# A change to a kernel

A Trainium2 kernel in raw Bass. Each change is traced through the code before it is run; then its result is given, and at the end why.

## The inputs

From the reference program:

~~~python
D_MODEL = 1024
BATCH = 1
SEQ = 512
DEPTH = 1
CTX_LEN = 256
GRID_W = 64
A_HEADS = 8
A_DH = 64
A_DV = 2 * A_DH
A_WIDTH = A_HEADS * A_DV
H_HEADS = 8
H_DK = 128
H_DV = 128
H_WIDTH = H_HEADS * H_DV
CHUNK = 64
Q_BLOCK = 128
ROPE_BASE = 10000.0
EPS = 1e-6
IN_COLS = (
    ("attn_k", A_HEADS * 2 * A_DH),
    ("attn_v", A_WIDTH),
    ("hgrn_i", H_WIDTH),
    ("hgrn_f_fwd", H_HEADS * H_DK),
    ("hgrn_f_bwd", H_HEADS * H_DK),
    ("attn_q", A_HEADS * 2 * A_DH),
    ("hgrn_q", H_HEADS * H_DK),
    ("attn_z", A_WIDTH),
    ("hgrn_z", H_WIDTH),
    ("merge_gate", 2 * D_MODEL),
)
IN_WIDTH = (4 * A_HEADS * A_DH + A_WIDTH + H_WIDTH + 3 * H_HEADS * H_DK
            + A_WIDTH + H_WIDTH + 2 * D_MODEL)
kernel_name = "hybrid_diffattn_hgrn2_dit_layer"
_drawn_inputs = setup_inputs
def setup_inputs(seed: int = 0) -> dict:
    key = jax.random.key(seed)
    ks = jax.random.split(key, 24)
    D = D_MODEL
    def nrm(k, shape, s):
        return jax.random.normal(k, shape, jnp.float32) * s
    return {
        "x": nrm(ks[0], (BATCH, SEQ, D), 1.0),
        "c": nrm(ks[1], (BATCH, D), 1.0),
        "ctx": nrm(ks[2], (BATCH, CTX_LEN, D), 1.0),
        "c_ctx": nrm(ks[3], (D,), 1.0),
        "w_mod": nrm(ks[4], (DEPTH, D, 3 * D), D ** -0.5),
        "b_mod": nrm(ks[5], (DEPTH, 3 * D), 0.02),
        "norm_gain": 1.0 + nrm(ks[6], (DEPTH, D), 0.02),
        "w_in": nrm(ks[7], (DEPTH, D, IN_WIDTH), D ** -0.5),
        "q_norm_gain": 1.0 + nrm(ks[8], (DEPTH, A_DH), 0.02),
        "k_norm_gain": 1.0 + nrm(ks[9], (DEPTH, A_DH), 0.02),
        "lambda_q1": nrm(ks[10], (DEPTH, A_DH), 0.1),
        "lambda_k1": nrm(ks[11], (DEPTH, A_DH), 0.1),
        "lambda_q2": nrm(ks[12], (DEPTH, A_DH), 0.1),
        "lambda_k2": nrm(ks[13], (DEPTH, A_DH), 0.1),
        "subln_gain": 1.0 + nrm(ks[14], (DEPTH, A_DV), 0.02),
        "hgrn_lb_fwd": nrm(ks[15], (DEPTH + 1, H_HEADS * H_DK), 0.5),
        "hgrn_lb_bwd": nrm(ks[16], (DEPTH + 1, H_HEADS * H_DK), 0.5),
        "hgrn_norm_gain": 1.0 + nrm(ks[17], (DEPTH, H_DV), 0.02),
        "w_br_attn": nrm(ks[18], (DEPTH, A_WIDTH, D), A_WIDTH ** -0.5),
        "w_br_hgrn": nrm(ks[19], (DEPTH, H_WIDTH, D), H_WIDTH ** -0.5),
        "w_out": nrm(ks[20], (DEPTH, D, D), D ** -0.5),
    }
def setup_inputs(seed=0):
    import zlib
    import numpy as np
    out = dict(_drawn_inputs(seed))
    spreads = {}
    factors = {'b_mod': 3.099,
     'norm_gain': 7.153,
     'q_norm_gain': 8.0,
     'k_norm_gain': 8.0,
     'lambda_q1': 8.0,
     'lambda_q2': 4.428,
     'subln_gain': 8.0,
     'hgrn_lb_fwd': 8.0,
     'hgrn_lb_bwd': 8.0,
     'hgrn_norm_gain': 8.0}
    for name, (base, spread) in spreads.items():
        noise = np.random.default_rng([zlib.crc32(name.encode()), seed]).standard_normal(out[name].shape)
        drawn = base * np.exp(spread * noise) if base else spread * noise
        out[name] = jnp.asarray(drawn.astype(out[name].dtype))
    for name, factor in factors.items():
        out[name] = (out[name] * factor).astype(out[name].dtype)
    return out
~~~

## The kernel

This version passes the check below. Parts that the changes do not touch are left out, as marked.

~~~python
from contextlib import ExitStack
import concourse.bass as bass
from concourse import mybir
F32 = mybir.dt.float32
F32R = mybir.dt.float32r
I32 = mybir.dt.int32
ALU = mybir.AluOpType
ACT = mybir.ActivationFunctionType
AX = mybir.AxisListType
P = 128
D = 1024
KB = D // P
TC = 256
TL = 512
T = TC + TL
HEADS = 8
PAIRS = HEADS // 2
DH = 64
# ... lines 19 to 21 left out
UC = 256
# ... lines 23 to 27 left out
LAT = slice(TC, T)
CTX = slice(0, TC)
A_UNIT = 4 * PAIRS + 4
# ... lines 31 to 39 stand in the diff
    if isinstance(p, int) and p == 0:
        return s % 2, (s - 3) // 2 if s % 2 else (s - 4) // 2
    return s % 2, (5 * p - 1 + (s - 1) // 2 if s % 2 else 6 * p - 2 + s // 2)
# ... lines 43 to 56 left out
        self.eng, self.sem, self.n = eng, sem, 0
# ... lines 58 to 61 left out
def hybrid_layer(nc, a, out):
    with ExitStack() as ctx:
        block = None
        def sem(name):
            return ctx.enter_context(nc.semaphore(name))
        base = (nc.sbuf_base + 63) // 64 * 64
        at = [base]
        def place(name, shape, dt=F32, offset=None):
            size = 1
            for d in shape[1:]:
                size *= d
            size *= 4
            if offset is None:
                offset = at[0]
                at[0] += (size + 31) // 32 * 32
            return nc.alloc_sbuf_tensor_at(name, shape, dt, offset=offset)
        hTh = place("hTh", [P, KB, T], F32R)
        hTl = place("hTl", [P, KB, T], F32R)
        wraw = [place(f"wraw{i}", [P, KB, UC]) for i in range(2)]
        wh = [place(f"wh{i}", [P, KB, UC], F32R) for i in range(2)]
        wl = [place(f"wl{i}", [P, KB, UC], F32R) for i in range(2)]
        ident = place("ident", [P, P])
        gate = place("gate", [P, D])
        mhalf = place("mhalf", [P, 16])
# ... lines 86 to 92 stand in the diff
        om = place("om", [P, 2, HEADS])
        nom = place("nom", [P, 2, HEADS])
        gH = place("gH", [P, 1])
# ... lines 96 to 110 left out
        R = (at[0] + 63) // 64 * 64
        K16 = 16384
        oTH = place("oTH", [P, HEADS, TL], offset=R)
        wmod = [place(f"wmod{u}", [P, KB, UC], offset=R + k * 8192) for u, k in
                enumerate((0, 1, 5, 7, 8, 9, 10, 11))]
# ... lines 116 to 121 stand in the diff
        zh = place("zh", [P, HEADS, TL], offset=o)
        o += K16
        K_ = place("K_", [P, 2, 2, T], offset=o); o += 12288
        Q_ = place("Q_", [P, 2, 2, TL], offset=o); o += 8192
        totE = place("totE", [P, 2, 2, T], offset=o); o += 12288
        totO = place("totO", [P, 2, 2, T // 2], offset=o); o += 6144
        mixQ = place("mixQ", [P, 2, TL], offset=o); o += 4096
# ... lines 129 to 134 stand in the diff
        oTA = place("oTA", [P, HEADS, TL], offset=R + K16)
        zA = place("zA", [P, HEADS, TL], offset=R + 2 * K16)
        ga = place("ga", [P, KB, TL], offset=R + 3 * K16)
        o2 = R + 3 * K16
        qn = place("qn", [P, 10, UC], offset=o2); o2 += 10240
# ... lines 140 to 142 left out
        rtmp = place("rtmp", [P, 4, 2 * UC], offset=o2); o2 += 8192
        rtmp_lam = place("rtmp_lam", [P, 4, DH], offset=o2 - 8192)
        o2 = (o2 + 63) // 64 * 64
        VA = place("VA", [P, 6, UC], offset=o2); o2 += 6144
# ... lines 147 to 154 left out
        yHh = place("yHh", [P, KB, TL], F32R, offset=R + 4 * K16)
        yHl = place("yHl", [P, KB, TL], F32R, offset=R)
        yAh = place("yAh", [P, KB, TL], F32R, offset=R + 5 * K16)
        ysig = place("ysig", [P, KB, TL], offset=R + 5 * K16)
        yAl = place("yAl", [P, KB, TL], F32R, offset=R + K16)
        mTh = place("mTh", [P, KB, TL], F32R, offset=R + 2 * K16)
        mTl = place("mTl", [P, KB, TL], F32R, offset=R + 3 * K16)
        gh = place("gh", [P, 2, 2, TL], offset=R + 6 * K16)
        xb = place("xb", [P, 4, D], offset=R + 4 * K16)
        ytmp = place("ytmp", [P, 2, 2, UC], offset=R + 6 * K16)
        PB = [ctx.enter_context(nc.psum_tensor(f"PB{i}", [P, 512], F32)) for i in range(2)]
        PX = ctx.enter_context(nc.psum_tensor("PX", [P, 6, 512], F32))
        LV = [PX[:, i, :] for i in range(2)]
        X = [PX[:, 2:4, :].rearrange("p a b -> p (a b)"),
             PX[:, 4:6, :].rearrange("p a b -> p (a b)")]
        SB = PX[:, 0:3, :].rearrange("p a b -> p (a b)")
        WB = PX[:, 3:5, :].rearrange("p a b -> p (a b)")
        OB = PX[:, 5, :]
# ... lines 173 to 186 stand in the diff
        act_chain = sem("act_chain")
        pool_chain = sem("pool_chain")
        sig_c = sem("sig_c")
        sc_ready = sem("sc_ready")
        mod_ready = sem("mod_ready")
        mod_final = sem("mod_final")
        ssx_ready = sem("ssx_ready")
# ... lines 194 to 250 left out
        ysig_ready = sem("ysig_ready")
        yH_ready = sem("yH_ready")
        yA_ready = sem("yA_ready")
# ... lines 254 to 260 stand in the diff
        out_done = sem("out_done")
        w_in = a["w_in"][0]
        w_mod = a["w_mod"][0]
        def unit_source(n):
            def cols(m, c0):
                return m[:, c0:c0 + UC].rearrange("(k p) c -> p k c", p=P)
            if n < A_UNIT:
                p, j = divmod(n, 4)
                if n >= 4 * PAIRS:
                    return cols(w_in, COL["hgrn_z"] + UC * (n - 4 * PAIRS))
                return cols(w_in, COL[("hgrn_f", "hgrn_b", "hgrn_q", "hgrn_i")[j]] + UC * p)
            if n < M_UNIT:
                n -= A_UNIT
                p, j = divmod(n, 4)
                if n >= 4 * PAIRS:
                    return cols(w_in, COL["gate_a"] + UC * (n - 4 * PAIRS))
                return cols(w_in, COL[("attn_q", "attn_k", "attn_z", "attn_v")[j]] + UC * p)
            if n < O_UNIT:
                kind, j = M_ORDER[n - M_UNIT][:2], int(M_ORDER[n - M_UNIT][2])
                if kind == "gh":
                    return cols(w_in, COL["gate_h"] + UC * j)
                return cols(a["w_br_attn"][0] if kind == "ba" else a["w_br_hgrn"][0], UC * j)
            return cols(a["w_out"][0], UC * (n - O_UNIT))
        block = ctx.enter_context(nc.Block())
        @block.sync
        def _(sp):
            sp.dma_start(xt[:, 0:2, :], a["ctx"][0].rearrange("(t p) d -> p t d", p=P)).then_inc(x_in, 16)
            sp.dma_start(xt[:, 2:6, :], a["x"][0].rearrange("(t p) d -> p t d", p=P)).then_inc(x_in, 16)
            def mod_load(u, dst, signal):
                sp.dma_start(dst[:], w_mod[:, u * UC:(u + 1) * UC].rearrange("(k p) c -> p k c", p=P)
                             ).then_inc(signal, 16)
            def unit_load(n):
                if n >= 2:
                    sp.wait_ge(lo_ready, n - 1)
                sp.dma_start(wraw[n % 2][:], unit_source(n)).then_inc(raw_ready[n % 2], 16)
            for i, u in enumerate(MOD_ORDER):
# ... lines 297 to 311 stand in the diff
            for n in range(8):
                sp.wait_ge(o_ready, n + 1)
                u, h = divmod(n, 2)
                sp.dma_start(ov[:, 2 * h:2 * h + 2, u * UC:(u + 1) * UC],
                             xb[:, 2 * h:2 * h + 2, u * UC:(u + 1) * UC]).then_inc(out_done, 16)
            sp.wait_ge(out_done, 16 * 8)
        @block.tensor
        def _(pe):
            def mm3(dst, xh, xl, yh, yl, first, last):
                nc.tensor.matmul(dst, xh, yh, start=first, stop=False)
                nc.tensor.matmul(dst, xh, yl, start=False, stop=False)
                return nc.tensor.matmul(dst, xl, yh, start=False, stop=last)
            def feature_block(dst, s, cb, cols, ks=range(KB), yh=hTh, yl=hTl):
                c = slice(cb * P, cb * P + P)
                for k in ks:
                    last = mm3(dst, wh[s][:, k, c], wl[s][:, k, c], yh[:, k, cols], yl[:, k, cols],
                               k == 0, k == KB - 1)
                return last
            def token_tile(dst, s, t, ks=range(KB), yh=hTh, yl=hTl):
                c = slice(t * P, t * P + P)
                for k in ks:
                    last = mm3(dst, yh[:, k, c], yl[:, k, c], wh[s][:, k, :], wl[s][:, k, :],
                               k == 0, k == KB - 1)
                return last
# ... lines 336 to 358 stand in the diff
                        pe.wait_ge(diag_ready, 2 * c + h + 1)
                        if not (isinstance(c, int) and c == 0):
# ... lines 361 to 370 left out
            def h_keysT(c, u):
                h, d = divmod(u, 2)
                pe.wait_ge(levels_ready, 16 * c + 14 + h + 1)
                if u >= 2:
                    pe.wait_ge(kv_used, 4 * c + u - 1)
                elif not (isinstance(c, int) and c == 0):
                    pe.wait_ge(oT_done, 2 * c)
                else:
                    pe.wait_ge(gate_ready, 1)
                for i, ch in enumerate(ORDER[d]):
                    last = nc.tensor.transpose(X[u % 2][:, i * P:i * P + P], K_[:, h, d, ch * CH:ch * CH + CH],
                                               ident[:])
                last.then_inc(kT_ready, 1)
            def h_kv(c, u):
                h, d = divmod(u, 2)
                pe.wait_ge(kT_copied, 4 * c + u + 1)
                pe.wait_ge(v_ready, 3 * c + 3)
                for i, ch in enumerate(ORDER[d]):
                    last = nc.tensor.matmul(X[u % 2][:, i * P:i * P + P], totE[:, h, d, i * CH:i * CH + CH],
                                            V[:, ch, h * P:h * P + P], start=True, stop=True)
                last.then_inc(kv_ready, 1)
            def h_out(c, h):
                pe.wait_ge(kv_used, 4 * c + 2 * h + 2)
                pe.wait_ge(scores_used, 16 * c + 14 + h + 1)
                for ch in range(NCH):
                    t = slice(ch * CH, ch * CH + CH)
                    dst = LV[h][:, t]
                    nc.tensor.matmul(dst, AT[:, h, t], V[:, 2 + ch, h * P:h * P + P], start=True, stop=False)
                    nc.tensor.matmul(dst, Q_[:, h, 0, t], S_[:, h, 0, ch, :], start=False, stop=False)
                    last = nc.tensor.matmul(dst, Q_[:, h, 1, t], S_[:, h, 1, ch, :], start=False, stop=True)
                last.then_inc(out_ready, 1)
            def h_outT(c, h):
                pe.wait_ge(onH_ready, 2 * c + h + 1)
                pe.wait_ge(kv_used, 4 * c + 4)
                for ch in range(NCH):
                    t = slice(ch * CH, ch * CH + CH)
                    last = nc.tensor.transpose(X[h][:, t], AT[:, h, t], ident[:])
                last.then_inc(oT_ready, 1)
            def h_core(c, s):
                if s == 0:
                    return
                if s < 8:
# ... lines 413 to 432 stand in the diff
                        q = 4 * (u // 4) + 2 * cb
                        for k in range(KB):
                            last = nc.tensor.matmul(PX[:, 2 + i, q:q + 2], wmod[u][:, k, cb * P:cb * P + P],
                                                    scT[:, k, :], start=(k == 0), stop=(k == KB - 1))
                    last.then_inc(mod_used, 1)
            def x_transposes(i):
                for g in range(4 * i, 4 * i + 4):
# ... lines 440 to 442 left out
                    for t0, t in enumerate(range(2) if c else range(2, 6)):
                        last = nc.tensor.transpose(LV[g % 2][:, t0 * P:t0 * P + P], xt[:, t, k * P:k * P + P],
                                                   ident[:])
                    last.then_inc(xT_ready, 1)
            def first_blocks(i):
                if i == 0:
                    pe.wait_ge(lo_ready, 1)
                for k in (2 * i, 2 * i + 1):
                    pe.wait_ge(h_split, 2 * k + 1)
                    for cb in range(2):
# ... lines 453 to 466 stand in the diff
            pe.wait_ge(xn_ready, 6)
            x_transposes(0)
# ... lines 469 to 472 left out
                mod_pair(i)
                x_transposes(i)
# ... lines 475 to 494 stand in the diff
                    h_core(p - 1, s)
            for s in range(11):
                if s < 3:
                    h_proj(PAIRS, s)
                else:
                    b, n = hblock(PAIRS, s)
                    u, cb = divmod(s - 3, 2)
# ... lines 502 to 508 stand in the diff
                h_core(PAIRS - 1, s)
            def a_proj(p, s, ks):
                b, n = ablock(p, s)
                j = -1 if s < 3 else 0 if s < 5 else 1 if s < 8 else 2
                ws, _, wn = unit(A_UNIT, p, j)
                if ks == 0:
                    if s in (0, 3, 5, 8):
                        pe.wait_ge(lo_ready, wn + 1)
                    open_block(b, n)
                if s >= 8:
                    last = feature_block(PB[b][:, :], ws, s - 8, LAT, range(4 * ks, 4 * ks + 4))
                else:
                    t = (2 * s if s < 3 else 2 + 2 * (s - 3) if s < 5 else 2 * (s - 5)) + ks
                    last = token_tile(PB[b][:, ks * UC:(ks + 1) * UC], ws, t)
                if ks == 1:
                    last.then_inc(blk_ready[b], 1)
            def ga_proj(s, ks):
                b, n = ablock(PAIRS, s)
                u, cb = divmod(s - 3, 2)
                if ks == 0:
                    if cb == 0:
                        pe.wait_ge(lo_ready, A_UNIT + 4 * PAIRS + u + 1)
                    open_block(b, n)
                last = feature_block(PB[b][:, :], u % 2, cb, LAT, range(4 * ks, 4 * ks + 4))
                if ks == 1:
                    last.then_inc(blk_ready[b], 1)
# ... lines 535 to 584 left out
            def a_outT(c, j):
# ... lines 586 to 589 left out
                nc.tensor.transpose(OB[:, 128:256], on[:], ident[:]).then_inc(oTA_ready, 1)
# ... lines 591 to 626 left out
            for i, what in enumerate(M_ORDER):
                n = M_UNIT + i
                pe.wait_ge(lo_ready, n + 1)
                for cb in range(2):
# ... lines 631 to 639 left out
                    last.then_inc(blk_ready[b], 1)
            pe.wait_ge(m_ready, 8)
            for i in range(4):
                pe.wait_ge(lo_ready, O_UNIT + i + 1)
                for half in range(2):
# ... lines 645 to 649 left out
                    last.then_inc(blk_ready[b], 1)
        @block.scalar
        def _(act):
            link = Chain(act, act_chain)
            f = nc.scalar.activation
            def load(dst, src, signal=const_in):
                act.dma_start(dst, src, allow_slow_non_contiguous=True).then_inc(signal, 16)
# ... lines 657 to 664 left out
            f(modT[:, 0:KB, :], scT[:], ACT.Sigmoid).then_inc(sig_c, 1)
# ... lines 666 to 668 left out
            act.sem_inc(ssx_ready, 1)
# ... lines 670 to 676 left out
            for g in range(2 * KB):
                k, c = divmod(g, 2)
                n = TC if c else TL
                if g % 4 == 0:
                    act.wait_ge(mod_final, g // 4 + 1)
# ... lines 682 to 693 left out
            def h_evac(p, s):
                b, n = hblock(p, s)
                act.wait_ge(blk_ready[b], n + 1)
# ... lines 697 to 707 left out
                if s < 9:
# ... lines 709 to 712 left out
                    else:
                        f(sig[:, i, d, LAT], PB[b][:, :], ACT.Sigmoid).then_inc(blk_free[b], 1)
                else:
                    if not (isinstance(p, int) and p == 0):
                        act.wait_ge(scores_ready, 16 * (p - 1) + 2)
                    f(qs[:, s - 9, :], PB[b][:, :], ACT.Sigmoid).then_inc(qsig_ready, 1)
            def halves(ap, l, which, n=TL):
                B = 1 << l
                return ap.rearrange("p (n two b) -> p n two b", two=2, b=B)[:, :, which, :]
            def h_mix(c, st):
                l = st - 1
                for h in range(2):
# ... lines 725 to 727 left out
                    elif not (isinstance(c, int) and c == 0):
                        act.wait_ge(scores_ready, 16 * c)
                    for dst, src, side in ((mixQ, Q_, 0), (mixK, K_, 1)):
                        cols = slice(0, TL) if side == 0 else LAT
                        f(halves(dst[:, h, :], l, 1 - side), halves(src[:, h, 0, cols], l, 1 - side), ACT.Copy)
                        last = f(halves(dst[:, h, :], l, side), halves(src[:, h, 1, cols], l, side), ACT.Copy)
                    last.then_inc(mix_ready, 1)
            def h_keysT_copy(c, u):
                h, d = divmod(u, 2)
                act.wait_ge(kT_ready, 4 * c + u + 1)
                f(totE[:, h, d, 0:640], X[u % 2][:, 0:640], ACT.Copy).then_inc(kT_copied, 1)
            def h_square(c, h):
                act.wait_ge(out_ready, 2 * c + h + 1)
                if not (isinstance(c, int) and c == 0):
                    act.wait_ge(rrH_ready, 2 * c)
                for ch in range(NCH):
                    last = f(mixQ[:, h, ch * P:ch * P + P], LV[h][:, ch * P:ch * P + P], ACT.Square,
                             accum_out=ssH[:, h, ch:ch + 1])
                link(last)
                act.sem_inc(sqH_ready, 1)
# ... lines 748 to 765 stand in the diff
                    sl, cnt, n = unit(base_, p, table[s])
                    act.wait_ge(raw_ready[sl], 16 * (cnt + 1))
                    f(wh[sl][:], wraw[sl][:], ACT.Copy).then_inc(hi_ready, 1)
            for s in range(3, 11):
                h_evac(0, s)
# ... lines 771 to 776 stand in the diff
                        h_outT_copy(p - 2, 1, 2 * (p - 2) + 1)
# ... lines 778 to 783 stand in the diff
                    b, n = hblock(PAIRS, s)
                    act.wait_ge(blk_ready[b], n + 1)
                    if s == 3:
                        act.wait_ge(sig_used, 2 * PAIRS)
                    f(zh[:, s - 3, :], PB[b][:, :], ACT.Sigmoid).then_inc(zsig_ready, 1)
# ... lines 789 to 801 left out
            for i, name in enumerate(("q_norm_gain", "k_norm_gain")):
                act.dma_start(gqk[:, i, :], a[name][0:1, :].to_broadcast([P, DH])).then_inc(const_in, 16)
            for i, name in enumerate(("lambda_q1", "lambda_k1", "lambda_q2", "lambda_k2")):
                act.dma_start(rtmp_lam[:, i, :], a[name][0:1, :].to_broadcast([P, DH])).then_inc(const_in, 16)
            act.wait_ge(lamd_ready, 1)
            f(lame[:], lame[:], ACT.Exp).then_inc(lame_ready, 1)
            def a_evac(p, s):
                b, n = ablock(p, s)
                act.wait_ge(blk_ready[b], n + 1)
# ... lines 811 to 817 left out
                elif s >= 8:
                    f(zA[:, 2 * p + s - 8, :], PB[b][:, :], ACT.Copy).then_inc(blk_free[b], 1)
# ... lines 820 to 887 left out
            def ga_evac(s):
                b, n = ablock(PAIRS, s)
                act.wait_ge(blk_ready[b], n + 1)
                f(ga[:, s - 3, :], PB[b][:, :], ACT.Copy).then_inc(ga_ready, 1)
# ... lines 892 to 907 left out
            def m_hi(i):
                sl, cnt, n = unit(M_UNIT, 0, i)
                if i >= 2:
                    b, c0 = mblock(2 * (i - 2) + 1)
                    act.wait_ge(blk_ready[b], c0 + 1)
# ... lines 913 to 921 left out
            for i, what in enumerate(M_ORDER):
                if what[:2] == "gh":
# ... lines 924 to 926 left out
                    for cb in range(2):
                        b, cnt = mblock(2 * i + cb)
                        act.wait_ge(blk_ready[b], cnt + 1)
                        f(gh[:, j % 2, cb, :], PB[b][:, :], ACT.Sigmoid).then_inc(gh_ready, 1)
                        act.wait_ge(gh_ready, 2 * j + cb + 1)
# ... lines 932 to 934 left out
            for i in range(4):
                b, c0 = mblock(2 * (10 + i) + 1)
                act.wait_ge(blk_ready[b], c0 + 1)
# ... lines 938 to 941 left out
        def _(dve):
            link = Chain(dve, dve_chain)
            v = nc.vector
            def bc(ap, shape):
                return ap.to_broadcast(shape)
            dve.wait_ge(sig_c, 1)
            v.tensor_tensor(scT[:], scT[:], modT[:, 0:KB, :], ALU.mult).then_inc(sc_ready, 1)
# ... lines 949 to 956 stand in the diff
                if g % 4 == 0:
                    i = g // 4
                    sh, sc = slice(2 * i, 2 * i + 2), slice(KB + 2 * i, KB + 2 * i + 2)
                    dve.wait_ge(mod_used, 2 * i + 2)
                    ps = PX[:, 2 + i, 0:8].rearrange("p (j c) -> p j c", c=2)
                    v.tensor_tensor(modT[:, sh, :], ps[:, 0:2, :], bc(bmT[:, sh].unsqueeze(2), [P, 2, 2]), ALU.add)
                    link(v.tensor_tensor(modT[:, sc, :], ps[:, 2:4, :], bc(bmT[:, sc].unsqueeze(2), [P, 2, 2]),
                                         ALU.add))
                    link(v.tensor_scalar(modT[:, sc, :], modT[:, sc, :], 1.0, None, ALU.add))
                    v.tensor_tensor(modT[:, sc, :], modT[:, sc, :], bc(ngT[:, sh].unsqueeze(2), [P, 2, 2]),
                                    ALU.mult).then_inc(mod_final, 1)
                dve.wait_ge(xT_used, g + 1)
                link(v.tensor_copy(hTh[:, k, cols], htmp[:, g % 2, 0:n]))
# ... lines 970 to 974 left out
            link(v.tensor_scalar(nom[:], om[:], -1.0, None, ALU.mult))
            def halves(ap, l, which):
                return ap.rearrange("p (n two b) -> p n two b", two=2, b=1 << l)[:, :, which, :]
            def h_qmul(p, i):
                b, n = hblock(p, 9 + i)
                dve.wait_ge(qsig_ready, 2 * p + i + 1)
                v.tensor_tensor(qs[:, i, :], PB[b][:, :], qs[:, i, :], ALU.mult).then_inc(q_ready, 1)
                dve.wait_ge(q_ready, 2 * p + i + 1)
                dve.sem_inc(blk_free[b], 1)
# ... lines 984 to 990 left out
            def h_prep_queries(p):
                for h in range(2):
                    v.tensor_tensor(ksum[:, h, :], K_[:, h, 0, LAT], K_[:, h, 1, LAT],
                                    ALU.add).then_inc(diag_ready, 1)
# ... lines 995 to 1020 left out
            def h_states(c, u):
                h, d = divmod(u, 2)
                dve.wait_ge(kv_ready, 4 * c + u + 1)
                order = (0, 1, 2, 3, 4) if d == 0 else (1, 0, 5, 4, 3)
                last_tot = tot(LEVELS, h, d)
                at_chunk = [0, 0, 1, 2, 3] if d == 0 else [3, 3, 2, 1, 0]
                link(v.tensor_copy(S_[:, h, d, at_chunk[0], :], X[u % 2][:, 0:P]))
                for i in range(1, 5):
                    ins = v.scalar_tensor_tensor(S_[:, h, d, at_chunk[i], :], S_[:, h, d, at_chunk[i - 1], :],
                                                 last_tot[:, order[i]:order[i] + 1],
                                                 X[u % 2][:, i * P:i * P + P], ALU.mult, ALU.add)
                    if i < 4:
                        link(ins)
                ins.then_inc(kv_used, 1)
            def h_norm(c, h):
                dve.wait_ge(rrH_ready, 2 * c + h + 1)
                dve.wait_ge(out_ready, 2 * c + h + 1)
                v.tensor_tensor(AT[:, h, :].rearrange("p (n t) -> p n t", n=NCH),
                                LV[h].rearrange("p (n t) -> p n t", n=NCH),
                                bc(rrH[:, h, :].unsqueeze(2), [P, NCH, CH]), ALU.mult).then_inc(onH_ready, 1)
            def h_slot(c, s):
                if 1 <= s < 8:
                    h_join(c, s - 1, 0)
                    h_join(c, s - 1, 1)
                    if s == 1:
                        h_pick(c, 0, 0)
# ... lines 1047 to 1060 stand in the diff
            v.tensor_tensor(gate[:], X[1], gate[:], ALU.add).then_inc(gate_ready, 1)
            h_prep_gates(0, 0)
            h_prep_gates(0, 1)
# ... lines 1064 to 1085 stand in the diff
                dve.wait_ge(oT_done, head + 1)
                v.tensor_tensor(oTH[:, head, :], oTH[:, head, :], zh[:, head, :], ALU.mult).then_inc(oTH_final, 1)
            dve.wait_ge(const_in, 16 * 18)
            link(v.tensor_scalar(gqk[:, 0, :], gqk[:, 0, :], DH ** -0.5, None, ALU.mult))
            for i in range(2):
                g = gqk[:, i:i + 1, :]
                v.tensor_tensor(cosg[:, i, :, :], cosg[:, i, :, :], bc(g, [P, 4, DH]), ALU.mult)
                for x_ in range(2):
                    for h in range(2):
                        lo = 32 * x_ + 16 * h
                        src = 32 * x_ + 16 * (1 - h)
                        v.tensor_tensor(sing[:, i, :, lo:lo + 16], sing[:, i, :, lo:lo + 16],
                                        bc(g[:, :, src:src + 16], [P, 4, 16]), ALU.mult)
            link(v.tensor_tensor(rtmp_lam[:, 0:4:2, :], rtmp_lam[:, 0:4:2, :], rtmp_lam[:, 1:4:2, :], ALU.mult))
            v.tensor_reduce(lame[:], rtmp_lam[:, 0:4:2, :], AX.X, ALU.add).then_inc(lamd_ready, 1)
            dve.wait_ge(lame_ready, 1)
            link(v.tensor_tensor(lamv[:], lame[:, 1:2], lame[:, 0:1], ALU.subtract))
            link(v.tensor_scalar(lamv[:], lamv[:], -LAM_INIT, None, ALU.add))
            v.tensor_scalar(gA[:], gA[:], 1.0 - LAM_INIT, None, ALU.mult).then_inc(tab_ready, 1)
            def a_rope(p, s):
                i = 5 * p + s - 3
                dve.wait_ge(raw_copied, i + 1)
                link_ss = v.tensor_reduce(ssn[:], rtmp[:, 1, :].rearrange("p (g d) -> p g d", d=DH), AX.X, ALU.add)
# ... lines 1109 to 1116 left out
                dst = qn[:, first:first + 2, :]
                if s == 5:
# ... lines 1119 to 1121 left out
                    v.tensor_tensor(dst.rearrange("p t (g d) -> p (t g) d", d=DH), g3(rtmp[:, 2, :]),
                                    bc(gqk[:, 1:2, :], [P, 8, DH]), ALU.mult).then_inc(qn_ready, 1)
                    return
                v.tensor_tensor(g3(rtmp[:, 2, :]), g3(rtmp[:, 0, :]), bc(rrn[:].unsqueeze(2), [P, 8, DH]),
                                ALU.mult).then_inc(u_ready, 1)
# ... lines 1127 to 1136 left out
                v.tensor_tensor(dst, rtmp[:, 3, :].rearrange("p (t c) -> p t c", t=2),
                                rtmp[:, 1, :].rearrange("p (t c) -> p t c", t=2), ALU.add).then_inc(qn_ready, 1)
# ... lines 1139 to 1142 left out
            def a_weights(c, j):
# ... lines 1144 to 1150 left out
                v.scalar_tensor_tensor(W_[:], E_[:, 1, :], coef[:, j, 0:1], E_[:, 0, :],
                                       ALU.mult, ALU.add).then_inc(w_ready, 1)
            def a_norm(c, j):
# ... lines 1154 to 1156 left out
                v.tensor_scalar(on[:], osb[:, j % 2, :], rrA[:, j:j + 1], None, ALU.mult).then_inc(onA_ready, 1)
# ... lines 1158 to 1190 left out
            for i, what in enumerate(M_ORDER):
                j = int(what[2])
                for cb in range(2):
                    k = 2 * j + cb
                    b, cnt = mblock(2 * i + cb)
                    if what[:2] == "ba":
                        dve.wait_ge(blk_ready[b], cnt + 1)
                        link(v.tensor_tensor(ga[:, k, :], PB[b][:, :], ga[:, k, :], ALU.mult))
                        dve.sem_inc(blk_free[b], 1)
                    elif what[:2] == "bh":
                        dve.wait_ge(blk_ready[b], cnt + 1)
# ... lines 1202 to 1204 left out
                        link(v.tensor_tensor(ga[:, k, :], ga[:, k, :], gh[:, j % 2, cb, :], ALU.add))
                        link(v.tensor_copy(mTh[:, k, :], ga[:, k, :]))
# ... lines 1207 to 1209 left out
            for n in range(8):
                u, half = divmod(n, 2)
                b, cnt = mblock(OUT_BLOCK + n)
                dve.wait_ge(blk_ready[b], cnt + 1)
                c = slice(u * UC, (u + 1) * UC)
                if n >= 2:
                    dve.wait_ge(o_ready, n - 1)
                link(v.tensor_tensor(ytmp[:, n % 2, :, :], PB[b][:, :].rearrange("p (t c) -> p t c", t=2),
                                     bc(gate[:, c].unsqueeze(1), [P, 2, UC]), ALU.mult))
                dve.sem_inc(blk_free[b], 1)
                xx = xb[:, 2 * half:2 * half + 2, c]
                v.tensor_tensor(xx, xx, ytmp[:, n % 2, :, :], ALU.add).then_inc(o_ready, 1)
        @block.gpsimd
        def _(pool):
            link = Chain(pool, pool_chain)
            g = nc.gpsimd
            def split_lo(sl, n):
                pool.wait_ge(hi_ready, n + 1)
                g.tensor_tensor(wl[sl][:], wraw[sl][:], wh[sl][:].bitcast(F32), ALU.subtract).then_inc(lo_ready, 1)
            def rsqrt(dst, src, scale, eps, done):
                link(g.tensor_scalar(dst, src, scale, eps, ALU.mult, ALU.add))
# ... lines 1231 to 1236 stand in the diff
            split_lo(1, 1)
            def h_rsqrt(c):
                for h in range(2):
                    pool.wait_ge(sqH_ready, 2 * c + h + 1)
# ... lines 1241 to 1255 stand in the diff
                link(g.tensor_tensor(rrA[:, j:j + 1], rrA[:, j:j + 1], eA[:, j:j + 1], ALU.add))
                g.tensor_tensor(rrA[:, j:j + 1], rrA[:, j:j + 1], mhalf[:, 0:1], ALU.pow).then_inc(rrA_ready, 1)
            def a_rope(p, s):
# ... lines 1259 to 1266 left out
                for t in range(2):
                    last = g.tensor_tensor(rtmp[:, 3, t * UC:(t + 1) * UC].rearrange("p (g d) -> p g d", d=DH),
                                           rtmp[:, 2, t * UC:(t + 1) * UC].rearrange("p (g d) -> p g d", d=DH),
                                           cosg[:, which, lat + t:lat + t + 1, :].to_broadcast([P, 4, DH]), ALU.mult)
                last.then_inc(t1_ready, 1)
            A_LO = {2: 1, 4: 2, 7: 3, 9: 4}
            def lo_after(p, s, table):
                if s in table:
                    sl, _, n = unit(A_UNIT, p, table[s])
# ... lines 1276 to 1301 left out
def shape_constants():
# ... lines 1303 to 1311 left out
    half = DH // 2
# ... lines 1313 to 1333 left out
~~~

## The check

Each version is built for the chip and then run in the instruction-level simulator with its race detector on. The run must end, and the outputs must be finite and agree with the reference within bounds. A version can fail by a data race, a semaphore race, a deadlock, NaN or inf, wrong values, a read of memory that it has not written, or a refusal by the build. The simulator fills memory that was never written with NaN and refuses most reads of bytes that still belong to an earlier tile.

## Change 1, to the kernel above

~~~diff
--- before.py
+++ after.py
@@ -31,9 +31,7 @@
 M_UNIT = A_UNIT + 4 * PAIRS + 4
 O_UNIT = M_UNIT + 12
 N_UNIT = O_UNIT + 4
-MOD_UNITS = 8
 MOD_ORDER = (0, 4, 1, 5, 2, 6, 3, 7)
-GATE_UNITS = 4
 def unit(base, p, j):
     return (base + j) % 2, 2 * p + (base + j) // 2, 4 * p + (base + j)
 def hblock(p, s):
@@ -86,7 +84,7 @@
         scT = place("scT", [P, KB, 2])
         bmT = place("bmT", [P, 16])
         modT = place("modT", [P, 16, 2])
-        gT = place("gT", [P, KB])
+        ones = place("ones", [P, P])
         ngT = place("ngT", [P, KB])
         lbraw = place("lbraw", [P, 2, 2, HEADS])
         lb = place("lb", [P, 2, HEADS])
@@ -116,6 +114,7 @@
         xt = place("xt", [P, 6, D], offset=R + K16)
         htmp = place("htmp", [P, 2, TL], offset=R + 3 * K16)
         sqx = place("sqx", [P, D], offset=R + 3 * K16 + 4096)
+        macc = place("macc", [P, 2, 2, UC], offset=R + 3 * K16 + 4096)
         o = R + K16
         qs = place("qs", [P, 2, TL], offset=o)
         sig = place("sig", [P, 2, 2, T], offset=o + 4096)
@@ -129,6 +128,7 @@
         mixK = place("mixK", [P, 2, TL], offset=o); o += 4096
         V = place("V", [P, 6, UC], offset=o); o += 6144
         AT = place("AT", [P, 2, TL], offset=o); o += 4096
+        gacc = place("gacc", [P, 4, UC], offset=o - 4096)
         S_ = place("S_", [P, 2, 2, NCH, P], offset=o); o += 8192
         masks = place("masks", [P, LEVELS + 1, CH], I32, offset=R + 6 * K16)
         ksum = place("ksum", [P, 2, TL], offset=o - 8192)
@@ -173,14 +173,13 @@
         start_in = sem("start_in")
         const_in = sem("const_in")
         c_in = sem("c_in")
-        mod_in = [sem(f"mod_in{u}") for u in range(MOD_UNITS)]
+        mod_in = [sem(f"mod_in{u}") for u in range(len(MOD_ORDER))]
         x_in = sem("x_in")
         xb_in = sem("xb_in")
         raw_ready = [sem(f"raw_ready{i}") for i in range(2)]
         hi_ready = sem("hi_ready")
         lo_ready = sem("lo_ready")
         mod_used = sem("mod_used")
-        gate_used = sem("gate_used")
         blk_ready = [sem(f"blk_ready{i}") for i in range(2)]
         blk_free = [sem(f"blk_free{i}") for i in range(2)]
         dve_chain = sem("dve_chain")
@@ -254,7 +253,9 @@
         gh_ready = sem("gh_ready")
         m_ready = sem("m_ready")
         gate_in = [sem(f"gate_in{u}") for u in range(4)]
-        gT_ready = sem("gT_ready")
+        ones_ready = sem("ones_ready")
+        macc_ready = sem("macc_ready")
+        gacc_ready = sem("gacc_ready")
         gate_bc = sem("gate_bc")
         gate_ready = sem("gate_ready")
         o_ready = sem("o_ready")
@@ -297,15 +298,12 @@
                 mod_load(u, wmod[u], mod_in[u])
                 if i in (3, 7):
                     unit_load(i // 4)
-            sp.wait_ge(mod_used, 3)
-            mod_load(8, wmod[0], gate_in[0])
-            mod_load(9, wmod[1], gate_in[1])
             for n in range(2, N_UNIT):
                 unit_load(n)
-                if n == 4:
-                    sp.wait_ge(gate_used, 2)
-                    mod_load(10, wmod[0], gate_in[2])
-                    mod_load(11, wmod[1], gate_in[3])
+                if n == 2:
+                    sp.wait_ge(mod_used, 8)
+                    for u in range(4):
+                        mod_load(8 + u, wmod[u], gate_in[u])
             sp.wait_ge(m_ready, 8)
             sp.dma_start(xb[:], a["x"][0].rearrange("(t p) d -> p t d", p=P)).then_inc(xb_in, 16)
             ov = out[0].rearrange("(t p) d -> p t d", p=P)
@@ -336,23 +334,25 @@
             def open_block(b, n):
                 if not (isinstance(n, int) and n == 0):
                     pe.wait_ge(blk_free[b], n)
-            def h_proj(p, s):
+            def h_proj(p, s, half=None):
                 b, n = hblock(p, s)
                 j = -1 if s < 3 else (s - 3) // 3
                 ws, _, wn = unit(0, p, j)
-                if s in (0, 3, 6, 9):
-                    pe.wait_ge(lo_ready, wn + 1)
-                open_block(b, n)
-                if s < 3:
-                    for i in range(2):
+                halves = (0, 1) if half is None else (half,)
+                if half != 1:
+                    if s in (0, 3, 6, 9):
+                        pe.wait_ge(lo_ready, wn + 1)
+                    open_block(b, n)
+                for i in halves:
+                    if s < 3:
                         last = token_tile(PB[b][:, i * UC:(i + 1) * UC], ws, 2 * s + i)
-                elif s in (5, 8):
-                    for cb in range(2):
-                        last = feature_block(PB[b][:, cb * UC:(cb + 1) * UC], ws, cb, CTX)
-                else:
-                    cb = (s - 3) % 3 if s < 9 else s - 9
-                    last = feature_block(PB[b][:, :], ws, cb, LAT)
-                last.then_inc(blk_ready[b], 1)
+                    elif s in (5, 8):
+                        last = feature_block(PB[b][:, i * UC:(i + 1) * UC], ws, i, CTX)
+                    else:
+                        cb = (s - 3) % 3 if s < 9 else s - 9
+                        last = feature_block(PB[b][:, :], ws, cb, LAT, range(4 * i, 4 * i + 4))
+                if half != 0:
+                    last.then_inc(blk_ready[b], 1)
             def h_scores(c, st):
                 for h in range(2):
                     if st == 0:
@@ -413,20 +413,28 @@
                     if s == 1:
                         h_scores(c, 0)
                     h_scores(c, s)
-                elif s == 8:
-                    h_keysT(c, 0)
-                    h_keysT(c, 1)
-                elif s == 9:
-                    h_kv(c, 0)
-                    h_kv(c, 1)
-                    h_keysT(c, 2)
-                    h_keysT(c, 3)
+                elif s < 10:
+                    h_kv(c, 2 * (s - 8))
+                    h_kv(c, 2 * (s - 8) + 1)
+            def h_inner(c, s):
+                if s < 10:
+                    h_keysT(c, 2 * (s - 8))
+                    h_keysT(c, 2 * (s - 8) + 1)
                 else:
-                    h_kv(c, 2)
-                    h_kv(c, 3)
                     h_out(c, 0)
                     h_out(c, 1)
             def mod_pair(i):
+                if i % 2:
+                    pe.wait_ge(ones_ready, 1)
+                    pe.wait_ge(macc_ready, i // 2 + 1)
+                    for u in range(2):
+                        for cb in range(2):
+                            for c in range(2):
+                                q = 4 * u + 2 * cb + c
+                                last = nc.tensor.matmul(PX[:, 2 + i, q:q + 1], macc[:, u, c, cb * P:cb * P + P],
+                                                        ones[:, 0:1], start=True, stop=True)
+                        last.then_inc(mod_used, 1)
+                    return
                 for u in (i, i + 4):
                     pe.wait_ge(mod_in[u], 16)
                     for cb in range(2):
@@ -453,14 +461,6 @@
                         last = feature_block(PB[1 - cb][:, :], 0, cb, LAT, [k])
                         if k == KB - 1:
                             last.then_inc(blk_ready[1 - cb], 1)
-            def mod_gate(u):
-                pe.wait_ge(gate_in[u], 16)
-                for cb in range(2):
-                    for k in range(KB):
-                        q = 4 * u + 2 * cb
-                        last = nc.tensor.matmul(PX[:, 5, 32 + q:34 + q], wmod[u % 2][:, k, cb * P:cb * P + P],
-                                                scT[:, k, :], start=(k == 0), stop=(k == KB - 1))
-                last.then_inc(gate_used, 1)
             pe.wait_ge(sc_ready, 1)
             mod_pair(0)
             pe.wait_ge(start_in, 16 * 4)
@@ -475,20 +475,22 @@
             first_blocks(2)
             first_blocks(3)
             pe.wait_ge(h_split, 2 * KB)
+            pe.wait_ge(mod_final, 4)
             for s in range(5, 11):
                 h_proj(0, s)
-                if s in (5, 8):
-                    pe.wait_ge(mod_final, 4)
-                    for u in range(2):
-                        mod_gate(2 * (s // 8) + u)
-            pe.wait_ge(gT_ready, 1)
-            for k in range(KB):
-                last = nc.tensor.matmul(X[1][:, k * P:k * P + P], gT[:, k:k + 1].to_broadcast([P, P]), ident[:],
-                                        start=True, stop=True)
-            last.then_inc(gate_bc, 1)
+                if s == 9:
+                    for half in range(2):
+                        pe.wait_ge(gacc_ready, half + 1)
+                        last = nc.tensor.matmul(X[1][:, half * 512:half * 512 + 512], ones[:],
+                                                gacc[:, 2 * half:2 * half + 2, :].rearrange("p u c -> p (u c)"),
+                                                start=True, stop=True)
+                    last.then_inc(gate_bc, 1)
             for p in range(1, PAIRS):
                 for s in range(11):
-                    h_proj(p, s)
+                    h_proj(p, s, 0 if s >= 8 else None)
+                    if s >= 8:
+                        h_inner(p - 1, s)
+                        h_proj(p, s, 1)
                     if s == 1 and p > 1:
                         h_outT(p - 2, 0)
                         h_outT(p - 2, 1)
@@ -502,7 +504,11 @@
                     if cb == 0:
                         pe.wait_ge(lo_ready, 4 * PAIRS + u + 1)
                     open_block(b, n)
-                    feature_block(PB[b][:, :], u % 2, cb, LAT).then_inc(blk_ready[b], 1)
+                    for half in range(2):
+                        if half == 1 and s >= 8:
+                            h_inner(PAIRS - 1, s)
+                        last = feature_block(PB[b][:, :], u % 2, cb, LAT, range(4 * half, 4 * half + 4))
+                    last.then_inc(blk_ready[b], 1)
                 if s == 1:
                     h_outT(PAIRS - 2, 0)
                     h_outT(PAIRS - 2, 1)
@@ -748,18 +754,16 @@
             def h_outT_copy(c, h, head):
                 act.wait_ge(oT_ready, 2 * c + h + 1)
                 f(oTH[:, head, :], X[h][:, 0:TL], ACT.Copy, scale=gH[:, 0:1]).then_inc(oT_done, 1)
+            def h_inner(c, s):
+                if s in (8, 9):
+                    h_keysT_copy(c, 2 * (s - 8))
+                    h_keysT_copy(c, 2 * (s - 8) + 1)
+                elif s == 10:
+                    h_square(c, 0)
+                    h_square(c, 1)
             def h_slot_core(c, s):
                 if s < 7:
                     h_mix(c, s + 1)
-                elif s == 8:
-                    h_keysT_copy(c, 0)
-                    h_keysT_copy(c, 1)
-                elif s == 9:
-                    h_keysT_copy(c, 2)
-                    h_keysT_copy(c, 3)
-                elif s == 10:
-                    h_square(c, 0)
-                    h_square(c, 1)
             HI_AT = {2: 1, 5: 2, 8: 3, 10: 4}
             def hi_after(base_, p, s, table):
                 if s in table:
@@ -771,6 +775,7 @@
                 hi_after(0, 0, s, {5: 2, 8: 3, 10: 4})
             for p in range(1, PAIRS):
                 for s in range(11):
+                    h_inner(p - 1, s)
                     h_evac(p, s)
                     if s == 1 and p > 1:
                         h_outT_copy(p - 2, 0, 2 * (p - 2))
@@ -778,6 +783,7 @@
                     h_slot_core(p - 1, s)
                     hi_after(0, p, s, HI_AT)
             for s in range(11):
+                h_inner(PAIRS - 1, s)
                 if s < 3:
                     h_evac(PAIRS, s)
                 else:
@@ -949,8 +955,29 @@
             dve.wait_ge(rrx_ready, 1)
             for t in range(6):
                 v.tensor_scalar(xt[:, t, :], xt[:, t, :], rrx[:, t:t + 1], None, ALU.mult).then_inc(xn_ready, 1)
+            def mod_sums(i):
+                for j, u in enumerate((i, i + 4)):
+                    dve.wait_ge(mod_in[u], 16)
+                    if i == 1:
+                        dve.wait_ge(ssx_ready, 1)
+                    else:
+                        dve.wait_ge(mod_used, 4)
+                    for k in range(KB):
+                        for c in range(2):
+                            dst = macc[:, j, c, :]
+                            if k == 0:
+                                last = v.tensor_scalar(dst, wmod[u][:, 0, :], scT[:, 0, c:c + 1], None, ALU.mult)
+                            else:
+                                last = v.scalar_tensor_tensor(dst, wmod[u][:, k, :], scT[:, k, c:c + 1], dst,
+                                                              ALU.mult, ALU.add)
+                        if k < KB - 1 or j == 0:
+                            link(last)
+                last.then_inc(macc_ready, 1)
+            mod_sums(1)
             dve.wait_ge(start_in, 16 * 4)
             for g in range(2 * KB):
+                if g == 8:
+                    mod_sums(3)
                 k, c = divmod(g, 2)
                 n = TC if c else TL
                 cols = CTX if c else LAT
@@ -1047,14 +1074,22 @@
                         h_pick(c, 0, 1)
                     h_pick(c, s, 0)
                     h_pick(c, s, 1)
-                elif s == 9:
-                    h_states(c, 0)
-                    h_states(c, 1)
-                elif s == 10:
-                    h_states(c, 2)
-                    h_states(c, 3)
-            dve.wait_ge(gate_used, 4)
-            v.tensor_copy(gT[:], PX[:, 5, 32:48].rearrange("p (k c) -> p k c", c=2)[:, :, 0]).then_inc(gT_ready, 1)
+                elif s in (8, 9):
+                    h_states(c, 2 * (s - 8))
+                    h_states(c, 2 * (s - 8) + 1)
+            for half in range(2):
+                for u in (2 * half, 2 * half + 1):
+                    dve.wait_ge(gate_in[u], 16)
+                for k in range(KB):
+                    for u in (2 * half, 2 * half + 1):
+                        if k == 0:
+                            last = v.tensor_scalar(gacc[:, u, :], wmod[u][:, 0, :], scT[:, 0, 0:1], None, ALU.mult)
+                        else:
+                            last = v.scalar_tensor_tensor(gacc[:, u, :], wmod[u][:, k, :], scT[:, k, 0:1],
+                                                          gacc[:, u, :], ALU.mult, ALU.add)
+                    if k < KB - 1:
+                        link(last)
+                last.then_inc(gacc_ready, 1)
             h_qmul(0, 0)
             h_qmul(0, 1)
             dve.wait_ge(gate_bc, 1)
@@ -1064,22 +1099,27 @@
             h_prep_queries(0)
             for p in range(1, PAIRS):
                 for s in range(11):
+                    if s == 9:
+                        h_qmul(p, 0)
                     h_slot(p - 1, s)
-                    if s >= 9:
-                        h_qmul(p, s - 9)
+                    if s == 10:
+                        h_qmul(p, 1)
                 h_prep_gates(p, 0)
                 h_norm(p - 1, 0)
                 h_norm(p - 1, 1)
                 h_prep_gates(p, 1)
                 h_prep_queries(p)
             for s in range(11):
-                h_slot(PAIRS - 1, s)
+                if s != 9:
+                    h_slot(PAIRS - 1, s)
                 if s >= 3:
                     b, n = hblock(PAIRS, s)
                     dve.wait_ge(zsig_ready, s - 2)
                     v.tensor_tensor(zh[:, s - 3, :], PB[b][:, :], zh[:, s - 3, :], ALU.mult).then_inc(zh_ready, 1)
                     dve.wait_ge(zh_ready, s - 2)
                     dve.sem_inc(blk_free[b], 1)
+                if s == 9:
+                    h_slot(PAIRS - 1, s)
             h_norm(PAIRS - 1, 0)
             h_norm(PAIRS - 1, 1)
             for head in range(HEADS):
@@ -1231,6 +1271,7 @@
                 n = dst.shape[-1]
                 return g.tensor_tensor(dst, dst, mhalf[:, 0:n], ALU.pow).then_inc(done, 1)
             link(g.memset(mhalf[:], -0.5))
+            g.memset(ones[:], 1.0).then_inc(ones_ready, 1)
             pool.wait_ge(ssx_ready, 1)
             rsqrt(rrx[:], ssx[:], 1.0 / D, EPS, rrx_ready)
             split_lo(0, 0)
@@ -1241,15 +1282,14 @@
                     rsqrt(rrH[:, h, :], ssH[:, h, :], 1.0 / P, EPS, rrH_ready)
             for p in range(PAIRS):
                 for j in (2, 3, 4, 5):
-                    if not (p == PAIRS - 1 and j >= 4):
-                        pass
+                    if j == 4 and p > 0:
+                        h_rsqrt(p - 1)
                     n = 4 * p + j
                     split_lo(n % 2, n)
-                    if j == 4 and p > 0:
-                        h_rsqrt(p - 1)
             for n in range(4 * PAIRS + 2, A_UNIT + 2):
+                if n == A_UNIT + 1:
+                    h_rsqrt(PAIRS - 1)
                 split_lo(n % 2, n)
-            h_rsqrt(PAIRS - 1)
             def a_rsqrt(c, j):
                 pool.wait_ge(sqA_ready, 8 * c + j + 1)
                 link(g.tensor_scalar(rrA[:, j:j + 1], ssA[:, j:j + 1], 1.0 / P, None, ALU.mult))
~~~

### Trace

1. The hunks, in the diff's order.
   - Constants `MOD_UNITS` and `GATE_UNITS` go; `mod_in` is sized by `len(MOD_ORDER)`, still 8.
   - `gT` (32 B) becomes `ones` (512 B). `macc` aliases `sqx`, and `gacc` aliases `AT`.
   - `gate_used` and `gT_ready` go; `ones_ready`, `macc_ready` and `gacc_ready` come.
   - SP loads the four gate units into `wmod[0..3]` after unit 2, behind `mod_used >= 8`.
   - PE: `h_proj` can run in halves; `h_inner` sits between halves for s = 8, 9, 10; odd `mod_pair` uses `macc` and `ones`; `mod_gate` is gone; the gate broadcast uses `gacc`.
   - ACT: key copies and squares move ahead of the slot's evacuation.
   - DVE: `mod_sums`, the gate sums, and a new order of `h_states` against `h_qmul` and the z product.
   - Pool: memset of `ones`; `h_rsqrt` moves before a split.

2. Layout relative to R. `xt` is 16384..40960, `wmod[2]` 40960..49152, `htmp` 49152..53248, `sqx`/`macc` 53248..57344, `wmod[3]` 57344..65536, `wmod[6]` 81920..90112. From `o = R + K16`: `K_` starts at 32768, `Q_` at 45056, `totE` is 53248..65536, `V` ends at 86016, and `AT`/`gacc` is 86016..90112. `macc` is 2·2·256·4 = 4096 B and fits; so does `gacc`. Growth is 480 B; lines 96 to 110 are left out, so the total cannot be formed.

3. Do the early gate loads destroy weights? `wmod[0]` and `wmod[2]` are read by PE, `wmod[1]` and `wmod[3]` by DVE in `mod_sums`. PE passes `macc_ready >= 1` and `>= 2` before the odd pairs' increments, two per pair, so `mod_used = 8` follows every reader. `K_`, `Q_` and `totE` overlap `wmod[2..3]`, but the printed `h_prep_gates(0, 0)` call comes after `gate_bc`, which PE raises after both `gacc_ready` values. Closed, as far as the printed calls show.

4. Is the PE summation right? Unit u = 1: `macc[:, 0, c, :]` accumulates `wmod[1][:, k, :] * scT[:, k, c]` over k = 0..7. The matmul with `ones[:, 0:1]` sums partitions into column `4*u + 2*cb + c` of bank 3, the last index being 7. DVE reads `0:8` as (j c), the same layout. For i = 3 the bank is 5. The operands are SBUF F32 and the output is PSUM. Closed.

5. Is `macc` reused safely? `mod_sums(1)` waits `ssx_ready`, which ACT raises after the squares; `mod_sums(3)` waits `mod_used >= 4`, after PE has read pair 1. Within a unit, the c = 1 operation of each k is linked before k + 1. The last one raises `macc_ready`. Closed. At g = 8 no cycle arises: PE reaches pair 3 after pairs 1 and 2, and DVE makes the second sums before the g = 12 wait on `mod_used >= 8`.

6. Who wrote `scT` before `mod_sums(1)` reads it, and what orders that read? DVE wrote it with `v.tensor_tensor(scT[:], scT[:], modT[:, 0:KB, :], ALU.mult).then_inc(sc_ready, 1)`. The printed lines then run on: `dve.wait_ge(rrx_ready, 1)`, six `xt` scalings, `mod_sums(1)`. Its waits are `mod_in[1]`, from SP, and `ssx_ready`, from ACT. The first two operations read `scT[:, 0, c:c + 1]`; the first `link` comes only after them.

7. Could `rrx_ready` carry the order? Pool raises it after `ssx_ready`, and ACT raises that after squaring `xt`. The only printed waiter on `sc_ready` is PE, and no PE signal is waited for by DVE before these reads. ACT lines 666 to 668 are left out; nothing printed makes them depend on `sc_ready`. The old DVE never read `scT` again, so it needed no such wait.

8. Does queue order serve instead? The Trainium skill's VectorE page says the DRAIN does not make a same-engine read-after-write safe, with a `[P,1]` scalar operand read stale in its measurement. It also says that one intervening DVE operation removes the staleness, and six lie here. So the values would probably be right, but no semaphore orders the pair. The kernel itself waits for this kind of thing: `dve.wait_ge(o_ready, n - 1)` orders even a same-engine reuse of `ytmp`. The access is unordered by semaphores.

9. Gate sums: `gacc` is written after `gate_in`, hence after `mod_used = 8`, so PE has read `wmod[6]`. Links separate the k steps; k = 7 raises `gacc_ready`. `ones.T @ gacc` broadcasts 512 columns into each of banks 4 and 5, and `mod_final >= 4` precedes, so DVE has finished its reads there. PE stops at s = 9 while DVE needs only the SP loads, so no cycle forms. `AT` is next written after `gate_bc`. Closed.

10. Split slots, p = 1. At s = 8 half 0 opens the block, `h_keysT(0, 0..1)` go to X, half 1 signals, and `h_kv` follows. At s = 9 `h_keysT(0, 2)` needs `kv_used >= 1`, from DVE at s = 8. Half 1 lets ACT and `h_qmul(1, 0)` run, then states 2 and 3. At s = 10 `h_out(0, 1)` needs `kv_used >= 4`, without needing half 1 of s = 10. Banks X and LV are not PB, so the open sum survives.

11. Tail, c = 3: DVE takes the s = 9 z product before states 2 and 3, matching PE; block 10 needs the s = 8 product, already done. Pool: `h_rsqrt(p - 1)` waits on squares that ACT does before unit 4p + 4's high part at s = 10. `h_rsqrt(3)` comes before split 21, after 18 to 20, which covers the last z unit, 19. ACT still converts weights after the evacuation. No deadlock appears.

12. Weighing: arithmetic, aliases and the new interleaving hold. The one open access is the first `scT` read on DVE after DVE's own write, on every schedule without a semaphore between them. A detector that asks for such an edge would report a data race first; one that accepts queue order on an engine would let the version through.

Verdict before the run: it fails with a data race (chance of passing: 36 in 100).

### Result

The version failed with a data race.

~~~text
RaceCondition: Single-core race (core 0)
READ(scT_60) without proper synchronization with prior op WRITE(scT_60) which is DVE instruction #1, but this READ is only synchronized with DVE instructions through #0.
Prior Instruction I-8850 : DVE TensorTensor wait:S[sig_c]>=1 out=[dt.float32@scT_60_set:[[16, 128], [1, 16]]] in=[dt.float32@scT_60_set:[[16, 128], [1, 16]], dt.float32@modT_62_set:[[32, 128], [1, 16]]] op=AluOpType.mult  update:S[sc_ready]++1
Current Instruction I-8860 : DVE TensorScalarPtr wait:S[ssx_ready]>=1 out=[dt.float32@macc_97_set:[[1024, 128], [1, 256]]] in=[dt.float32@wmod1_87_set:[[2048, 128], [1, 256]], dt.float32@scT_60_set:[[16, 128], [1, 1]]] op0=AluOpType.mult reverse0=False op1=AluOpType.bypass reverse1=False apply_transpose=False is_tensor_scalar_addr=False is_scalar_tensor_tensor=False is_tensor_tensor_scan=False negate_second_output=False 
~~~

## Trying a fix

Steps 6 to 8 found this fault. WRITE(scT_60) is I-8850, DVE instruction #1, which raises `sc_ready`; I-8860, the first read in `mod_sums(1)`, waits only on `ssx_ready` and is synchronized through #0. DVE must wait for `sc_ready` once before `mod_sums(1)`.

~~~diff
--- before.py
+++ after.py
@@ -974,4 +974,5 @@
                             link(last)
                 last.then_inc(macc_ready, 1)
+            dve.wait_ge(sc_ready, 1)
             mod_sums(1)
             dve.wait_ge(start_in, 16 * 4)
~~~

The write's own increment now precedes every later `scT` read on DVE, so `mod_sums(3)` and the gate sums are covered by the same wait. `sc_ready` has one increment, made by an earlier DVE instruction, so the wait adds neither a deadlock nor a count to keep. The remaining risk is a fault hidden behind the first one, in the aliases of `macc` and `gacc`, the split slots or the unseen lines; the trace and the printed waits speak against it. Chance of passing: 86 in 100.

The patched version passed the check.

The run confirms that the one wait removes the reported race and that no second fault shows in the simulator; the patched version was not run on a chip. The patch cures the fault: DVE now waits for its own `sc_ready` increment before the first reading of `scT`. It takes back no line of the change. Placed just after the `scT` product, the same wait would also order the read.

## Why change 1 failed

The deciding rule comes from the message: for this detector a same-engine read-after-write on DVE needs a wait or an explicit drain, and queue order does not count. The Trainium skill's VectorE page agrees that the DRAIN does not make such a read safe. Before the change the printed DVE code did not read `scT` again, and PE, which did, waited with `pe.wait_ge(sc_ready, 1)`.

On a chip (not run), the same page says that one intervening DVE operation removes the stale read, and six lie here. By that measurement only the checker objects.

The trace in hindsight. The forecast was right. Step 6 decided it by listing the waits between the `scT` write and its first read, step 7 ruled out `rrx_ready` and `ssx_ready`, and step 8 weighed queue order. Steps 5 and 7 rested on left-out ACT lines; the message confirms that the wait on `ssx_ready` gave no order to the write. The result settles step 12's open doubt: this detector does not accept queue order on DVE.

To carry over. When a change makes an engine read back a buffer that it wrote itself, look on that engine, between the write and the read, for an explicit drain or for a wait that can pass only once the write has completed, through the write's own semaphore or through one ordered after it; other intervening instructions may protect the chip but do not by themselves satisfy this race detector.
